# A change to a kernel

A Trainium2 kernel in Tile. Each change is traced through the code before it is run; then its result is given, and at the end why.

## The inputs

From the reference program:

~~~python
D_MODEL = 1024
BATCH = 1
SEQ = 256
DEPTH = 2
DEC_BATCH = 8
DEC_SEQ = 1
PAST_LEN = 2048
PAGE_SIZE = 128
N_EVEN = (DEPTH + 1) // 2
N_ODD = DEPTH // 2
GLA_HEADS = 4
GLA_DV = D_MODEL // 8
GLA_DK = GLA_DV // 2
GLA_RANK = 16
GLA_TAU = 16.0
GLA_CHUNK = 64
GLA_QK = GLA_HEADS * GLA_DK
GLA_V = GLA_HEADS * GLA_DV
SG_HEADS = 4
SG_CHUNK = 128
SG_WIDTH = D_MODEL // 2
SG_DH = SG_WIDTH // SG_HEADS
CONV_WIDTH = D_MODEL // 2
CONV_K = 31
CONV_BUF = CONV_K - 1
POOL_WIDTH = D_MODEL // 2
POOL_WINDOWS = (2, 4, 8, 16)
POOL_GROUPS = 4
POOL_DG = POOL_WIDTH // POOL_GROUPS
POOL_BUF = 15
D_FF = 2816
EPS = 1e-6
EVEN_IN = 2 * GLA_QK + 2 * GLA_V + GLA_RANK + 2 * SG_WIDTH
EVEN_MIX = GLA_V + SG_WIDTH
EVEN_SPLITS = (GLA_QK, 2 * GLA_QK, 2 * GLA_QK + GLA_V, 2 * GLA_QK + 2 * GLA_V,
               2 * GLA_QK + 2 * GLA_V + GLA_RANK, 2 * GLA_QK + 2 * GLA_V + GLA_RANK + SG_WIDTH)
ODD_IN = 2 * CONV_WIDTH + POOL_WIDTH
ODD_MIX = CONV_WIDTH + POOL_WIDTH
~~~

The reference program's inputs, by name, type and shape:

~~~text
x_prompt: float32 [1, 256, 1024]
x_sample: float32 [8, 1, 1024]
state_gla: float32 [1, 8, 4, 64, 128]
state_conv: float32 [1, 8, 30, 512]
state_pool: float32 [1, 8, 15, 512]
norm_g: float32 [2, 3, 1024]
ff_in: float32 [2, 2, 1024, 5632]
ff_out: float32 [2, 2, 2816, 1024]
ev_w_in: float32 [1, 1024, 2576]
ev_w_gate: float32 [1, 16, 256]
ev_b_gate: float32 [1, 256]
ev_gla_g: float32 [1, 4, 128]
ev_sg_ln_g: float32 [1, 512]
ev_sg_ln_b: float32 [1, 512]
ev_sg_w: float32 [1, 4, 128, 128]
ev_sg_b: float32 [1, 4, 128]
ev_w_out: float32 [1, 1024, 1024]
od_w_in: float32 [1, 1024, 1536]
od_conv_w: float32 [1, 31, 512]
od_conv_b: float32 [1, 512]
od_ln_g: float32 [1, 512]
od_ln_b: float32 [1, 512]
od_pool_w: float32 [1, 4, 128, 128]
od_pool_scale: float32 [1, 512]
od_w_out: float32 [1, 1024, 1024]
norm_f: float32 [1024]
~~~

## The kernel

This version passes the check below. Parts that the changes do not touch are left out, as marked.

~~~python
from contextlib import ExitStack
import numpy as np
import concourse.bacc as bacc
import concourse.bass as bass
import concourse.tile as tile
from concourse import mybir
from concourse._compat import with_exitstack
from concourse.bass_utils import run_bass_kernel_spmd
F32 = mybir.dt.float32
F32R = mybir.dt.float32r
I32 = mybir.dt.int32
AF = mybir.ActivationFunctionType
ALU = mybir.AluOpType
AX = mybir.AxisListType
PSUM = bass.MemoryType.PSUM
DRAM = bass.MemoryType.DRAM
P = 128
D = 1024
KT = D // P
SEQ = 256
NB = 8
T = SEQ + NB
# ... lines 23 to 42 left out
    return [(cols[c][0], k, cols[c][1], cols[c][2]) for c, k in col_steps(len(cols), KT, lead)]
def even_in_cols():
    w = ("ev_in",)
    cols = [(w, 1536, 16)]
    cols += [(w, 256 + P * i, P) for i in range(2)]
    cols += [(w, P * i, P) for i in range(2)]
    cols += [(w, 512 + P * i, P) for i in range(4)]
    cols += [(w, 2064 + P * i, P) for i in range(4)]
# ... lines 51 to 57 stand in the diff
    cols = pools[:POOL_FIRST]
    for i in range(4):
        cols += [(w, P * i, P), (w, 512 + P * i, P)]
    return cols + pools[POOL_FIRST:]
OUT_GROUPS = {"ev_out": ((0, 1, 2, 3, 4, 5), (6,), (7,)), "od_out": ((0, 1, 2, 4, 5, 3), (6,), (7,))}
OUT_KS = {"ev_out": ((4, 5, 6, 7), (0, 1, 2, 3)), "od_out": ((7, 6, 5, 4), (0, 1, 2, 3))}
FIRST_BLOCK, OUT_BLOCK = {"ev_out": 1, "od_out": 6}, 3
def blocks(g, n):
# ... lines 66 to 80 left out
            order += col_order(even_in_cols())
            order += out_order(("ev_out",))
        else:
            order += col_order(odd_in_cols())
            order += out_order(("od_out",))
        order += col_order(ff_in_cols(l, 1)) + ff_out_order(l, 1)
    return order
ORDER = weight_order()
# ... lines 89 to 96 stand in the diff
V_NF = 48
V_GLA = 56
V_CB = 60
V_LG = 64
V_LB = 68
V_PS = 72
V_CW = 76
V_W00 = V_CW + 4 * 31
NV = V_W00 + 4
# ... lines 106 to 110 left out
def host_consts():
    c = np.zeros((P, NC_), np.float32)
    c[:, C_ID:C_ID + P] = np.eye(P)
    s = np.arange(P)[:, None]
    t = np.arange(64)[None, :]
    s64 = s % 64
    for li, h in enumerate(LEVELS[:6]):
        same = (s64 // (2 * h)) == (t // (2 * h))
# ... lines 119 to 121 left out
    tt = np.arange(P)[None, :]
    c[:, C_TRI:C_TRI + P] = s <= tt
    for i in range(4):
        win = 2 << i
        c[:, C_CORR + 16 * i:C_CORR + 16 * (i + 1)] = win / np.minimum(np.arange(16) + 1, win)
    m = np.zeros((P, NM), np.float32)
    m[:, 0:P] = s <= tt
    for li, h in enumerate(LEVELS):
        mid = (tt // (2 * h)) * 2 * h + h
        up = (tt // h) % 2 == 1
        e = np.where(up, (s >= mid) & (s <= tt), (s > tt) & (s < mid))
# ... lines 133 to 137 left out
def trunk(ctx, tc, a, o):
    nc = tc.nc
    uses = {}
    class Buffers:
        def __init__(self, pool, bufs):
            self.pool, self.bufs, self.names = pool, bufs, {}
        def tile(self, shape, dtype, tag=None, name=None, bufs=None):
            if tag is None:
                return self.pool.tile(shape, dtype, name=name)
            n = bufs or self.bufs
            t = self.pool.tile(shape, dtype, tag=tag, name=name, bufs=n)
            names = self.names.setdefault(tag, [])
            if len(names) >= n:
                old = uses.pop(names[-n], None)
                if old:
                    uses[t.tensor.name] = [(0, P, 0, 1 << 20, max(u[4] for u in old), "free", True)]
            names.append(t.tensor.name)
            return t
    def pool(on, name, bufs=1, **kw):
        return Buffers(on.enter_context(tc.tile_pool(name=name, bufs=bufs, **kw)), bufs)
# ... lines 158 to 164 left out
    psm = pool(ctx, "psm", 4, space=PSUM)
    ps1 = pool(ctx, "ps1", 2, space=PSUM)
    ps2 = pool(ctx, "ps2", 1, space=PSUM)
# ... lines 168 to 174 left out
    vec = cst.tile([P, NV], F32, name="vec")
    nc.sync.dma_start(vec, a["vecs"])
    xall = act.tile([P, KT, T], F32, name="x")
    x = [xall[:, k, :] for k in range(KT)]
    con = cst.tile([P, NC_], F32, name="con")
    ident = con[:, C_ID:C_ID + P]
    class Clock:
        now = 0.0
        credit = 0.0
    SEM = 130.0
# ... lines 185 to 191 stand in the diff
    cur = {"slots": False, "chain": False, "rate": 300.0, "table": AF.Silu}
    DELAY = {("dve", "dve"): 127.0, ("act", "act"): 143.0, ("dve", "act"): 128.0, ("act", "dve"): 142.0,
             ("dve", "pe"): 250.0, ("act", "pe"): 260.0, ("pe", "dve"): 196.0, ("pe", "act"): 196.0,
             ("pe", "pe"): 0.0}
    TABLES = (AF.Silu, AF.Sigmoid, AF.Exp, AF.Ln, AF.Gelu_apprx_tanh)
    def width(ap):
        n = 1
# ... lines 199 to 206 left out
    def arrive(ap, at):
        name, p0, p1, lo, hi = span(ap)
        uses.setdefault(name, []).append((p0, p1, lo, hi, at, "dma", True))
# ... lines 210 to 225 left out
    def pe_run(ins, out, lhsT, rhs, cost):
        tc.keep_in_program_order(ins)
        t = Clock.now
        Clock.now = run_at("pe", t, out, (lhsT, rhs), cost)
        return Clock.now - t
    def product(out, lhsT, rhs, start, stop):
        n = width(rhs)
        if rhs.dtype == F32R:
            cost = n / 2.4 + 3.0
        else:
            cost = max(n * 4 / 2.4, 214.0) if lhsT.ap[0][1] > 64 else max(n * 4 / 2.4, 110.0)
            if lhsT.ap[0][1] == 64 and n == 64:
                cost = 40.0
        return pe_run(nc.tensor.matmul(out, lhsT=lhsT, rhs=rhs, start=start, stop=stop), out, lhsT, rhs, cost)
    def matmul(out, lhsT, rhs, start=True, stop=True):
        Clock.credit -= product(out, lhsT, rhs, start, stop)
# ... lines 242 to 247 stand in the diff
        def __init__(self, eng, key):
            self.eng, self.key = eng, key
        def __getattr__(self, name):
            f = getattr(self.eng, name)
            def call(*args, **kw):
                ins = tc.keep_in_program_order(f(*args, **kw))
                aps = [v for v in list(args) + list(kw.values()) if hasattr(v, "shape")]
# ... lines 255 to 257 left out
                if self.key == "act":
# ... lines 259 to 263 left out
                elif self.key == "pool":
# ... lines 265 to 272 left out
                E[self.key] = run_at(self.key, E[self.key], out, aps, t)
                return ins
            return call
    V, A, G = Engine(nc.vector, "dve"), Engine(nc.scalar, "act"), Engine(nc.gpsimd, "pool")
    def produce(name, at=None):
        avail[name] = Clock.now if at is None else at
    def need(*names):
        for n in names:
            while n not in avail or avail[n] > Clock.now:
                yield 50.0
# ... lines 283 to 285 left out
    def do(eng, *fs, after=0.0):
        while E[eng] > Clock.now + SLACK[eng] or after > Clock.now + 200.0:
            yield 50.0
        for f in fs:
            f()
        return E[eng] + SEM
    def until(t):
        while t > Clock.now - 50.0:
            yield 50.0
    def acquire(lock, n=1):
        while sum(t <= Clock.now for t in locks[lock]) < n:
            yield 50.0
        locks[lock].sort()
        del locks[lock][:n]
    def release(lock, at=0.0):
        if lock is not None:
            locks[lock].append(at)
    def idle():
        t = Clock.now
        Clock.credit = cur["rate"]
# ... lines 306 to 310 left out
    def take(lock):
        n = 0
        while not locks[lock]:
# ... lines 314 to 316 left out
        locks[lock].remove(min(locks[lock]))
    def slot():
        while Clock.credit <= 0.0:
            cur["slots"] = True
            yield 0.001
    def spawn(*gs):
        for g in gs:
            gens.append([g, 0.0])
# ... lines 325 to 345 left out
    def tick():
        Clock.credit = min(Clock.credit + cur["rate"], cur["rate"])
# ... lines 348 to 360 left out
    def load_chunk(issue=True):
# ... lines 362 to 365 left out
        if issue:
            tc.keep_in_program_order(nc.sync.dma_start(r[:, :n * P], a["wts"][c, :, :n * P]))
            raw_at[c] = max([Clock.now] + [u[4] for u in uses.get(r.tensor.name, ())]) + 4200.0
            arrive(r, raw_at[c])
    def split_hi(q=0, parts=1):
# ... lines 371 to 374 left out
        sl = slice(q * w, (q + 1) * w)
        A.activation(his[h][:, sl], raw[h][:, sl], AF.Copy)
# ... lines 377 to 379 left out
    def split_lo(q=0, parts=1):
# ... lines 381 to 384 left out
        sl = slice(q * w, (q + 1) * w)
# ... lines 386 to 390 left out
    def start():
# ... lines 392 to 394 left out
        at = 3650.0
        for what, i, q in (("x", 0, 2), ("w", 0, 0), ("w", 0, 1), ("x", 2, 4), ("w", 1, 0), ("x", 4, 6), ("w", 1, 1),
                           ("w", 2, 0), ("x", 6, 8), ("w", 2, 1), ("w", 3, 0), ("w", 3, 1)):
            if what == "x":
                nc.sync.dma_start(xall[:, i:q], a["xt"][:, i:q])
                arrive(xall[:, i:q], at)
            else:
                sl = slice(q * n, (q + 1) * n)
                nc.sync.dma_start(raw[i][:, sl], a["wts"][i, :, sl])
                raw_at[i] = at
                arrive(raw[i][:, sl], at)
            at += 740.0
        nc.sync.dma_start(con, a["consts"])
        arrive(con, at + 400.0)
        sqs = [tmp.tile([P, T], F32, tag="acc", name="start_acc", bufs=1)] + [tmp.tile([P, T], F32, tag=("sq", "rt", "gg", "sa")[k // 2], name=f"start_sq{k}")
                              for k in range(1, KT)]
        for what, k in (("x", 0), ("w", 0), ("x", 1), ("w", 1), ("x", 2), ("s", 1), ("w", 0), ("x", 3), ("x", 4),
                        ("w", 1), ("x", 5), ("w", 0), ("x", 6), ("s", 3), ("w", 1), ("x", 7), ("s", 5), ("s", 7)):
            if what == "x":
                g = vec[:, V_NG + k:V_NG + k + 1]
                xh[k] = part(act, f"start_xh{k}", f"xh{k}")
                xl[k] = part(act, f"start_xl{k}", f"xl{k}")
                A.activation(xh[k], x[k], AF.Copy, scale=g)
# ... lines 418 to 420 left out
            elif what == "s":
                A.activation(sqs[k], x[k], AF.Square)
# ... lines 423 to 431 left out
        cur["acc"] = [sqs[0], sqs[1]]
# ... lines 433 to 453 left out
    def wmm(ps, key, src, want, start, stop):
        if want not in avail:
            finish(want)
        xh, xl = src()
        hi, lo = next_tile(key)
# ... lines 459 to 462 left out
    def mm_psum(name):
        return psm.tile([P, 512], F32, tag="mm", name=name)
    def s1_psum(name):
        return ps1.tile([P, 512], F32, tag="s1", name=name)
# ... lines 467 to 483 left out
        V.scalar_tensor_tensor(out=t, in0=t, scalar=-10.0 / 3.0, in1=t, op0=ALU.add, op1=ALU.mult)
        V.scalar_tensor_tensor(out=y, in0=t, scalar=5.0, in1=y, op0=ALU.add, op1=ALU.mult)
        V.tensor_mul(t, y, y)
        V.scalar_tensor_tensor(out=t, in0=t, scalar=-0.0263671875, in1=v, op0=ALU.mult, op1=ALU.mult)
        V.scalar_tensor_tensor(out=y, in0=t, scalar=0.5625, in1=y, op0=ALU.add, op1=ALU.mult)
    def tok_blocks():
        return ((0, 0, P), (1, P, P), (2, 2 * P, NB))
    def bcast_cols(dst, r, col0, stride):
        for b, t0, n in tok_blocks():
            c = col0 + b * stride
            matmul(dst[:, t0:t0 + n], r[0:n, c:c + 1].to_broadcast([n, P]), ident[0:n, 0:n])
    def tok_sums(ps, src, col0, stride):
        srcs = src if isinstance(src, list) else [src]
# ... lines 497 to 507 left out
    def feed(k, gcol, name):
        h = part(act, f"{name}_xh{k}", f"xh{k}")
        l = part(act, f"{name}_xl{k}", f"xl{k}")
        g = vec[:, gcol + k:gcol + k + 1]
        t = yield from do("act", lambda: A.activation(h, x[k], AF.Copy, scale=g))
# ... lines 513 to 516 left out
    def squares(k, name):
        if k == 0:
            cur["acc"] = tmp.tile([P, T], F32, tag="acc", name=f"{name}_acc", bufs=1)
            yield from do("act", lambda: A.activation(cur["acc"], x[k], AF.Square))
        else:
            yield from acquire("sq")
            sq = tmp.tile([P, T], F32, tag="sq", name=f"{name}_sq{k}")
            t = yield from do("act", lambda: A.activation(sq, x[k], AF.Square))
# ... lines 525 to 528 left out
            t = yield from do("dve", lambda: V.tensor_add(cur["acc"], cur["acc"], sq), after=t)
# ... lines 530 to 532 left out
    def norm(name, src):
        yield from need(f"{src}_acc{KT - 1}")
        yield from acquire("s1")
        ps = s1_psum(f"{name}_ss")
        tok_sums(ps, cur["acc"], 0, 1)
        got = {}
        t = yield from do("dve", lambda: got.update(v=mean_eps(ps, 1, D, f"{name}_v")), after=Clock.now)
        release("s1", t)
        t = yield from do("dve", lambda: got.update(r=rsqrt(got["v"], 3, name)))
        yield from until(t)
        yield from acquire("s1")
        pb = s1_psum(f"{name}_pb")
        bcast_cols(pb, got["r"], 0, 1)
        rb = cur["rb"] = tmp.tile([P, T], F32, tag="rb", name=f"{name}_rb", bufs=1)
# ... lines 547 to 550 left out
    def columns(cols, evac, tag, src, lead=0):
        ps = {}
        waiting = []
        spawn_first(norm(tag, src))
        for ci, k in col_steps(len(cols), KT, lead):
            if k == 0:
                if lead and ci in (4, 5):
                    if ci == 4:
                        take("s2")
                        both = ps2.tile([P, 1024], F32, tag="s2", name=f"{tag}_c45")
# ... lines 561 to 575 left out
    def resid(m, ps, rb, gcol, name, lock="mm"):
# ... lines 577 to 595 left out
    def split_act(src, hi, lo, scale=None, after=0.0):
# ... lines 597 to 604 left out
    def swiglu(l, i, src, next_g, after=None):
        name = f"ff{l}{i}"
        with ExitStack() as on:
            gp = pool(on, f"g{l}{i}")
            if G_PAD[l, i]:
                gp.tile([P, G_PAD[l, i]], F32, name=f"{name}_pad")
# ... lines 611 to 647 left out
    def mixer_out(w, yh, yl, next_g, name):
        ps = {}
        first, second = OUT_KS[w]
        for g in OUT_GROUPS[w]:
            for ms in blocks(g, FIRST_BLOCK[w]):
                for k in first:
                    for m in ms:
                        if k == first[0] and m in (4, 5):
                            if m == 4:
                                take("s2")
                                both = ps2.tile([P, 1024], F32, tag="s2", name=f"{name}_o45")
# ... lines 659 to 672 left out
    def even_mixer(src, next_g):
        with ExitStack() as on:
# ... lines 675 to 701 left out
            w0 = ev.tile([P, 4, NB], F32, name="w0")
# ... lines 703 to 721 left out
            def gate():
# ... lines 723 to 731 left out
                both = evb.tile([P, 1024], F32, tag="big", name="gate_e")
# ... lines 733 to 779 left out
                ps = ps2.tile([P, 1024], F32, tag="s2", name=f"ex{p}{b}")
# ... lines 781 to 785 left out
                e = evb.tile([P, 8, P], F32, tag="big", name=f"e{p}{b}")
# ... lines 787 to 790 left out
                xk = evb.tile([P, 8, P], F32, tag="big", name=f"xk{p}{b}")
                xq = evb.tile([P, 8, P], F32, tag="big", name=f"xq{p}{b}")
# ... lines 793 to 801 left out
            def scores(p, b):
                yield from need(f"xk{p}{b}")
                yield from acquire("s2")
                ps = ps2.tile([P, 2, 512], F32, tag="s2", name=f"sc{p}{b}")
# ... lines 806 to 809 left out
                for lev in range(7):
                    for h2, r in halves:
                        for c in range(2):
                            cs = slice(c * 64, c * 64 + 64)
# ... lines 814 to 837 left out
            def cross(p):
                yield from need(f"xk{p}0", f"xk{p}1")
                yield from acquire("s1", 2)
                yield from slot()
                both = [s1_psum(f"cr{p}{h2}") for h2 in range(2)]
                for h2, ps in enumerate(both):
                    r = slice(h2 * 64, h2 * 64 + 64)
                    matmul(ps[:, :P], XK[p, 0][r, 7, :], XQ[p, 1][r, 0, :])
                for h2, ps in enumerate(both):
                    pb = PB[2 * p + h2] = ev.tile([P, P], F32, tag=f"pb{p}{h2}", name=f"pb{p}{h2}")
                    t = yield from do("act", lambda: A.copy(pb, ps[:, :P]), after=Clock.now)
                    release("s1", t)
                produce(f"pb{p}", t)
                yield from need(f"sc{p}0", f"sc{p}1")
                for _ in range(4):
                    release("big")
            ksE = ev.tile([P, 2, 256], F32, name="ksE")
            def suffixes():
                yield from need("la", "ktok")
                yield from acquire("s1")
                yield from slot()
                ps = s1_psum("ks")
                for b in range(2):
# ... lines 861 to 864 left out
                    for lt, bb in terms:
                        for src in (la_h, la_l):
                            matmul(ps[:, b * 256:(b + 1) * 256], lt, src[:, bb * 256:(bb + 1) * 256],
                                   n == 0, n == 2 * len(terms) - 1)
                            n += 1
                t = yield from do("act", lambda: A.activation(ksE.rearrange("p b d -> p (b d)"), ps, AF.Exp,
                                                              scale=1.0 / 16), after=Clock.now)
                release("s1", t)
# ... lines 873 to 875 left out
            def final_state():
                yield from need("ksE", "vtok0", "vtok1")
                yield from acquire("s1")
                yield from slot()
                ps = s1_psum("fs")
                for h in range(4):
                    r = slice((h % 2) * 64, (h % 2) * 64 + 64)
                    cs = slice((h // 2) * P, (h // 2 + 1) * P)
                    for b in range(2):
                        matmul(ps[r, cs], ksE[:, b, h * 64:(h + 1) * 64], vtok[b][:, h * P:(h + 1) * P], b == 0, b == 1)
                fs = ev.tile([P, 256], F32, name="fs_sb")
                t = yield from do("act", lambda: A.copy(fs, ps[:, :256]), after=Clock.now)
                release("s1", t)
                nc.gpsimd.dma_start(o["gla_p"], fs)
            def sample_load(p):
                yield from need("vtok2", "xk11")
                yield from acquire("big")
                S[p] = evb.tile([P, NB, P], F32, tag="big", name=f"S{p}")
                nc.gpsimd.dma_start(S[p], a["sgla"][:, p])
                arrive(S[p], Clock.now + 5000.0)
                produce(f"S{p}", Clock.now + 5000.0)
            def sample_state(p):
                yield from need(f"S{p}", "os")
                yield from acquire("big")
                vb = evb.tile([P, NB, P], F32, tag="big", name=f"vb{p}")
                src = vbd.rearrange("b (p h d) -> p h b d", p=2, h=2)
                for h2 in range(2):
                    nc.gpsimd.dma_start(vb[h2 * 64:(h2 + 1) * 64], src[p, h2].partition_broadcast(64))
                arrive(vb, Clock.now + 6000.0)
                yield 6000.0
                t = [0.0] * NB
                for b0 in (0, 4):
                    for b in range(b0, b0 + 4):
                        t[b] = yield from do("act", lambda: A.activation(S[p][:, b], S[p][:, b], AF.Copy,
                                                                         scale=sa[:, p * NB + b:p * NB + b + 1]))
                for b in range(NB):
                    yield from do("dve", lambda: V.scalar_tensor_tensor(
                        out=S[p][:, b], in0=vb[:, b], scalar=kT[p][:, SEQ + b:SEQ + b + 1], in1=S[p][:, b],
                        op0=ALU.mult, op1=ALU.add), after=t[b])
                release("big")
                release("big", E["dve"] + 4000.0)
                nc.gpsimd.dma_start(o["gla_s"][:, p], S[p])
            def sample_q():
                yield from need("sa", "q0", "q1", "k0", "k1")
                halves = [(p, h2, slice(h2 * 64, h2 * 64 + 64)) for p in range(2) for h2 in range(2)]
                yield from do("dve", *[lambda p=p, h2=h2, r=r: V.tensor_mul(
                    qbd[r, p, :, h2], qT[p][r, SEQ:T], sa[r, p * NB:(p + 1) * NB]) for p, h2, r in halves])
                t = yield from do("dve", *[lambda p=p, h2=h2, r=r: V.tensor_mul(
                    qk[r, p, h2, :], qT[p][r, SEQ:T], kT[p][r, SEQ:T]) for p, h2, r in halves])
# ... lines 925 to 929 left out
            def readout(p):
                yield from need(f"pt{p}0", f"pt{p}1", f"pb{p}", "vtok0", "vtok1", "vln0", "vln1", "vln2")
                oT = out_tile()
                yield from acquire("s1")
                yield from slot()
                ps = s1_psum(f"o{p}")
                for h2 in range(2):
                    h = 2 * p + h2
                    hs = slice(h * P, (h + 1) * P)
# ... lines 939 to 942 left out
                    yield from slot()
                t = yield from do("act", lambda: A.copy(oT[:, 2 * p:2 * p + 2, 0:SEQ],
                                                        ps.rearrange("p (h t) -> p h t", h=2)), after=Clock.now)
                release("s1", t)
                produce(f"o{p}", t)
            def readout_sample():
                yield from need("S0", "S1", "qs", "vln0", "vln1", "vln2", "v3")
                oT = out_tile()
                yield from acquire("s1")
                ps = s1_psum("os")
                yield from slot()
                matmul(ps[:, 32:64], mat[:, 9 * P:10 * P].bitcast(F32), qk.rearrange("p a h b -> p (a h b)"))
                for p in range(2):
                    for b in range(NB):
                        yield from slot()
                        c = (p * NB + b) * 2
                        matmul(ps[:, c:c + 2], S[p][:, b, :], qbd[:, p, b, :])
                t = yield from do("dve", *[lambda h=h: V.tensor_mul(
                    oT[:, h, SEQ:T], vT[h][:, SEQ:T], ps[:, 32 + h * NB:32 + (h + 1) * NB]) for h in range(4)],
                    *[lambda p=p: V.tensor_add(
                        oT[:, 2 * p:2 * p + 2, SEQ:T], oT[:, 2 * p:2 * p + 2, SEQ:T],
                        ps[:, p * 16:(p + 1) * 16].rearrange("p (b h) -> p h b", h=2)) for p in range(2)],
                    after=Clock.now)
                release("s1", t)
                produce("os", t)
            def onorm():
                yield from need("os")
                sq = []
                for h in range(4):
                    yield from need(f"o{h // 2}")
# ... lines 973 to 975 left out
                    t = yield from do("act", lambda: A.activation(sq[h], osum["o"][:, h], AF.Square))
                yield from until(t)
                yield from acquire("s1")
                yield from slot()
                ps = s1_psum("osum")
                for h in range(4):
                    quarter(ps[32 * h:32 * h + 32, :T], mat[:, 9 * P:9 * P + 32].bitcast(F32), sq[h], True, True, h)
# ... lines 983 to 987 left out
                release("s1", t)
# ... lines 989 to 993 left out
            def oscale(h):
                yield from need("or", f"r{h}")
                oT = osum["o"]
                t = yield from do("dve", lambda: V.scalar_tensor_tensor(
                    out=oT[:, h], in0=oT[:, h], scalar=vec[:, V_GLA + h:V_GLA + h + 1], in1=rT[h],
                    op0=ALU.mult, op1=ALU.mult))
                produce(f"og{h}", t)
            def out_parts(name, i0, *after):
                yield from need(*after)
                yield from acquire("big", 2)
                hi = evb.tile([P, 4, T], F32R, tag="big", name=f"{name}h")
                lo = evb.tile([P, 4, T], F32R, tag="big", name=f"{name}l")
# ... lines 1006 to 1008 left out
            def oout(p):
                yield from need(f"og{2 * p}", f"og{2 * p + 1}", "oa")
                yield from acquire("s1", 2)
                yield from slot()
                pbs = []
                for h in (2 * p, 2 * p + 1):
                    q = slice(32 * h, 32 * h + 32)
                    pbs.append((h, s1_psum(f"ob{h}")))
                    matmul(pbs[-1][1][:, :T], ident[q, 32 * h:32 * h + 1].to_broadcast([32, P]), osum["r"][q])
# ... lines 1018 to 1020 left out
                for h, pb in pbs:
# ... lines 1022 to 1024 left out
                    release("s1", t)
                    spawn(osplit(h, m, t))
# ... lines 1027 to 1030 left out
            def lnorm():
# ... lines 1032 to 1041 left out
                for b, _, n in tok_blocks():
                    yield from need(f"vln{b}")
# ... lines 1044 to 1057 left out
            def mixed(h):
                yield from need("ln", f"u{h}", "ob")
                hs = slice(h * P, (h + 1) * P)
                yield from acquire("s1")
                yield from slot()
                ps = s1_psum(f"mx{h}")
                for b in range(2):
                    matmul(ps[:, b * P:(b + 1) * P], vln[b][:, hs], wst[:, h, :])
                matmul(ps[:, SEQ:T], vln[2][:, hs], w0[:, h, :])
                yield from acquire("oo")
                m = ev2.tile([P, T], F32, tag="oo", name=f"mxt{h}")
                t = yield from do("dve", lambda: V.tensor_add(
                    m[:, 0:SEQ].rearrange("p (b t) -> p b t", b=2), ps[:, 0:SEQ].rearrange("p (b t) -> p b t", b=2),
                    sgb[:, h, :].unsqueeze(1).to_broadcast([P, 2, P])),
                    lambda: V.tensor_scalar(m[:, SEQ:T], ps[:, SEQ:T], sgb[:, h, 0:1], None, op0=ALU.add),
                    lambda: V.tensor_mul(m, m, uT[h]), after=Clock.now)
                release("s1", t)
# ... lines 1075 to 1077 left out
            def to_dram():
                yield from need("vtok2")
                nc.gpsimd.dma_start(vbd, vtok[2])
                produce("vbd")
            def scaled(dst, src):
                t = yield from do("dve", lambda: V.tensor_mul(dst, src, cur["rb"]))
                release("mm")
                return t
            def evac(ci, ps):
                rb = cur["rb"]
                src = ps[:, :T]
                if ci == 0:
                    t = yield from do("dve", lambda: V.tensor_mul(zT[0:16, :], ps[0:16, :T], rb[0:16]))
                    release("mm")
                    produce("z", t)
                elif ci < 3:
                    t = yield from scaled(kT[ci - 1], src)
                    produce(f"k{ci - 1}", t)
                elif ci < 5:
                    p = ci - 3
                    t = yield from do("dve", lambda: V.scalar_tensor_tensor(
                        out=qT[p], in0=src, scalar=64 ** -0.5, in1=rb, op0=ALU.mult, op1=ALU.mult))
                    release("mm")
                    produce(f"q{p}", t)
                elif ci < 9:
                    h = ci - 5
                    vT[h] = ev.tile([P, T], F32, tag=f"vg{h}", name=f"vT{h}")
                    t = yield from scaled(vT[h], src)
                    produce(f"v{h}", t)
                elif ci < 13:
                    h = ci - 9
                    t = yield from scaled(gv[:, h], src)
                    yield from need("ex11", "exks")
                    t = yield from do("act", lambda: A.activation(gv[:, h], gv[:, h], AF.Gelu_apprx_tanh), after=t)
                    produce(f"g{h}", t)
                elif ci < 17:
                    h = ci - 13
                    t = yield from scaled(uT[h], src)
                    yield from need("ex11", "exks")
                    t = yield from do("act", lambda: A.activation(uT[h], uT[h], AF.Gelu_apprx_tanh), after=t)
                    produce(f"u{h}", t)
                else:
                    h = ci - 17
                    t = yield from scaled(rT[h], src)
                    t = yield from do("act", lambda: A.activation(rT[h], rT[h], AF.Silu), after=t)
# ... lines 1123 to 1125 left out
            spawn(gate())
            for p in range(2):
                spawn(exponents(p, 0), exponents(p, 1), scores(p, 0), scores(p, 1), cross(p))
            spawn(k_tok(), suffixes())
            spawn(*[tok_layout(vtok[b], vT, b, vs, f"vtok{b}") for b in (2, 0, 1)], to_dram())
            spawn(sample_q(), sample_load(0), sample_load(1))
            spawn(*[tok_layout(vln[b][0:tok_blocks()[b][2]], [gv[:, i] for i in range(4)], b, gs, f"vln{b}") for b in range(3)])
            spawn(lnorm(), readout_sample(), readout(0), readout(1), onorm(), final_state())
            spawn(out_parts("ob", 4, "S0", "S1"), out_parts("oa", 0, "or"), *[mixed(h) for h in range(4)])
            for p in range(2):
                spawn(oscale(2 * p), oscale(2 * p + 1), oout(p))
            spawn(sample_state(0), sample_state(1))
# ... lines 1138 to 1148 stand in the diff
            xs = od.tile([P, 4, NB, 16], F32, name="xs")
            nc.gpsimd.dma_start(xs, a["spool"])
            pw = od.tile([P, 4, P], F32, name="pw")
            nc.gpsimd.dma_start(pw, a["poolw"])
            for i in range(4):
                nc.gpsimd.memset(gp[i][:, 0:30], 0.0)
                nc.gpsimd.memset(gp[i][:, 30 + SEQ:], 0.0)
                nc.gpsimd.memset(xp[i][:, 0:15], 0.0)
            cv = [od.tile([P, T], F32, name=f"cv{i}") for i in range(4)]
            oneN = od.tile([P, P], F32, name="oneN")
            nc.gpsimd.memset(oneN, 1.0 / 512)
            yh, yl = [None] * 8, [None] * 8
# ... lines 1161 to 1184 stand in the diff
                        out, src = late.pop(0)
                        tc.keep_in_program_order(nc.gpsimd.dma_start(out, src))
                        n += 1
# ... lines 1188 to 1205 stand in the diff
                pr = od2.tile([P, NB, 31], F32, tag="pr", name=f"pr{i}")
                V.tensor_mul(pr, gs[:, i], vec[:, w0:w0 + 31].unsqueeze(1).to_broadcast([P, NB, 31]))
                V.tensor_reduce(out=cv[i][:, SEQ:T], in_=pr, op=ALU.add, axis=AX.X)
                V.tensor_scalar(cv[i][:, SEQ:T], cv[i][:, SEQ:T], vec[:, V_CB + i:V_CB + i + 1], None, op0=ALU.add)
            def pooled(i, rb, ps):
                win = 2 << i
                yield from do("dve", lambda: V.tensor_mul(xp[i][:, 15:15 + SEQ], ps[:, 0:SEQ], rb[:, 0:SEQ]),
                              lambda: V.tensor_mul(xs[:, i, :, 15], ps[:, SEQ:T], rb[:, SEQ:T]))
                late.append((o["pool_p"][:, i], xp[i][:, SEQ:SEQ + 15]))
                if i == 0:
                    late.append((o["pool_s"], xs))
                release("mm")
                yield from acquire("pool")
                yield from acquire("pd")
                pd = pds[i] = od2.tile([P, T], F32, tag="pd", name=f"pd{i}")
                s, n = xp[i], 1
                while n < win:
                    w = od.tile([P, 15 + SEQ], F32, tag=f"pw{n % 3}", name=f"pw{i}_{n}")
                    yield from do("dve", lambda: V.tensor_add(w[:, 2 * n - 1:], s[:, 2 * n - 1:],
                                                              s[:, n - 1:15 + SEQ - n]))
                    s, n = w, 2 * n
                ss = sml.tile([P, NB], F32, tag="pss", name=f"pss{i}")
                t = yield from do(
                    "dve",
                    lambda: V.tensor_mul(s[:, 15:31], s[:, 15:31], con[:, C_CORR + 16 * i:C_CORR + 16 * (i + 1)]),
                    lambda: V.scalar_tensor_tensor(out=pd[:, 0:SEQ], in0=s[:, 15:15 + SEQ], scalar=1.0 / win,
                                                   in1=xp[i][:, 15:15 + SEQ], op0=ALU.mult, op1=ALU.subtract),
                    lambda: V.tensor_reduce(out=ss, in_=xs[:, i, :, 16 - win:16], op=ALU.add, axis=AX.X),
                    lambda: V.scalar_tensor_tensor(out=pd[:, SEQ:T], in0=ss, scalar=1.0 / win, in1=xs[:, i, :, 15],
# ... lines 1235 to 1237 left out
            def pool_mm(i):
                yield from need(f"pd{i}")
                yield from acquire("s1")
                yield from slot()
                pp = s1_psum(f"pp{i}")
                matmul(pp[:, :T], pw[:, i, :], pds[i])
                release("pd")
                t = yield from split_act(pp[:, :T], yh[4 + i], yl[4 + i], scale=vec[:, V_PS + i:V_PS + i + 1],
                                         after=Clock.now)
                release("s1", t)
                produce(f"od_y{4 + i}", t)
            def evac(ci, ps):
                rb = cur["rb"]
                ci -= POOL_FIRST
                if 0 <= ci < 8:
                    i = ci // 2
                    if ci % 2 == 0:
                        yield from acquire("ta")
                        keep[i] = tmp.tile([P, T], F32, tag="ta", name=f"ga{i}")
                        t = yield from do("dve", lambda: V.tensor_mul(keep[i], ps[:, :T], rb))
                        release("mm")
                        produce(f"ga{i}", t)
                    else:
                        yield from need(f"ga{i}")
                        yield from acquire("sa")
                        yield from acquire("gg")
                        g = tmp.tile([P, T], F32, tag="sa", name=f"gt{i}")
                        t = yield from do("dve", lambda: V.tensor_mul(g, ps[:, :T], rb))
# ... lines 1266 to 1273 stand in the diff
                                          after=t)
                        release("ta")
                        release("gg")
                        produce(f"glu{i}", t)
                        yield from until(t)
                        late.append((o["conv_p"][:, i], gp[i][:, SEQ:SEQ + 30]))
                        yield from do("dve", lambda: conv_sample(i))
                        if i == 3:
                            late.append((o["conv_s"], gs))
                else:
                    yield from pooled(3 - POOL_FIRST - ci if ci < 0 else 11 - POOL_FIRST - ci, rb, ps)
            def mean():
                yield from need("cd0", "cd1", "cd2")
                yield from acquire("rt")
                some = tmp.tile([P, T], F32, tag="rt", name="cvsum")
                t = yield from do("dve", lambda: V.tensor_add(some, cv[0], cv[1]),
                                  lambda: V.tensor_add(some, some, cv[2]))
                yield from until(t)
                yield from need("cd3")
                yield from acquire("s1")
                mu = s1_psum("mu")
                matmul(mu[:, :T], oneN, some, True, False)
                matmul(mu[:, :T], oneN, cv[3], False, True)
                release("rt")
                t = yield from do("dve", *[lambda i=i: V.tensor_sub(cv[i], cv[i], mu[:, :T]) for i in range(4)],
                                  after=Clock.now)
                release("s1", t)
                yield from acquire("sq", 2)
                yield from acquire("rt", 2)
                sq = [tmp.tile([P, T], F32, tag=("sq", "rt")[i // 2], name=f"csq{i}") for i in range(4)]
                t = yield from do("act", *[lambda i=i: A.activation(sq[i], cv[i], AF.Square) for i in range(4)])
                t = yield from do("dve", lambda: V.tensor_add(sq[0], sq[0], sq[1]),
                                  lambda: V.tensor_add(sq[2], sq[2], sq[3]),
                                  lambda: V.tensor_add(sq[0], sq[0], sq[2]))
                yield from until(t)
                yield from acquire("s1")
                vs = s1_psum("cvar")
                tok_sums(vs, sq[0], 0, 1)
                for lock in ("sq", "sq", "rt", "rt"):
                    release(lock)
                got = {}
                t = yield from do("dve", lambda: got.update(v=mean_eps(vs, 1, 512, "cvv")), after=Clock.now)
                release("s1", t)
                t = yield from do("dve", lambda: got.update(r=rsqrt(got["v"], 3, "cv")))
                yield from until(t)
                yield from acquire("s1")
                pb = s1_psum("cvb")
                bcast_cols(pb, got["r"], 0, 1)
                for i in range(4):
                    yield from acquire("ta")
                    c = tmp.tile([P, T], F32, tag="ta", name=f"cn{i}")
                    t = yield from do("dve", lambda: V.tensor_mul(c, cv[i], pb[:, :T]), after=Clock.now)
                    spawn(silu(i, c, t))
                release("s1", t)
            def silu(i, c, t):
                yield from acquire("gg")
                s = tmp.tile([P, T], F32, tag="gg", name=f"cs{i}")
                t = yield from do("act", lambda: A.activation(s, c, AF.Silu, scale=vec[:, V_LG + i:V_LG + i + 1],
                                                              bias=vec[:, V_LB + i:V_LB + i + 1]), after=t)
                release("ta")
# ... lines 1334 to 1340 stand in the diff
    for i in range(WARM):
        wp = s1_psum(f"warm{i}")
        matmul(wp[:, :256], warm[:, :P], warm)
    start()
    swiglu(0, 0, "start", V_NG + 8)
# ... lines 1346 to 1369 stand in the diff
        def scaled(m):
            yield from need(f"ff11n_x{m}")
            yield from do("act", lambda: A.activation(yt[:, m], x[m], AF.Copy, scale=vec[:, V_NF + m:V_NF + m + 1]))
            produce(f"yt{m}")
        got = {}
        def first_sums():
            yield from need(f"ff11n_acc{KT - 2}")
            yield from acquire("s1")
            yield from slot()
            ps = s1_psum("fin_s6")
            tok_sums(ps, cur["acc"], 0, 1)
            t = yield from do("dve", lambda: got.update(v=mean_eps(ps, 1, D, "fin_v")), after=Clock.now)
            release("s1", t)
        spawn(first_sums())
        swiglu(1, 1, "odn", None, after=scaled)
        v6 = got["v"]
        ps = s1_psum("fin_ss")
# ... lines 1387 to 1390 left out
        V.scalar_tensor_tensor(out=v6[:, 0:2], in0=ps[:, 0:2], scalar=1.0 / D, in1=v6[:, 0:2], op0=ALU.mult, op1=ALU.add)
        V.scalar_tensor_tensor(out=v6[0:NB, 2:3], in0=ps[0:NB, 2:3], scalar=1.0 / D, in1=v6[0:NB, 2:3],
                               op0=ALU.mult, op1=ALU.add)
# ... lines 1394 to 1396 left out
        pb = s1_psum("fin_pb")
        bcast_cols(pb, r, 0, 1)
        finish(*[f"yt{m}" for m in range(KT)])
        for m, n, q in ((0, 1, nc.sync), (1, 1, nc.scalar), (2, 2, nc.sync), (4, 2, nc.scalar), (6, 2, nc.sync)):
            V.tensor_mul(yt[:, m:m + n], yt[:, m:m + n], pb[:, :T].unsqueeze(1).to_broadcast([P, n, T]))
            q.dma_start(o["y"][:, m:m + n], yt[:, m:m + n])
def pack_inputs(inp):
    f = {k: np.asarray(v) for k, v in inp.items()}
# ... lines 1405 to 1410 left out
    wts = np.zeros((NCHUNK, P, CT, P), np.float32)
    for n, (w, k, c0, nc_) in enumerate(ORDER):
        wts[n // CT, :, n % CT, :nc_] = mats[w][k * P:(k + 1) * P, c0:c0 + nc_]
    def cols(v):
        return v.reshape(-1, P).T
    vec = np.zeros((P, NV), np.float32)
    vec[:, V_NG:V_NG + 48] = cols(f["norm_g"])
    vec[:, V_NF:V_NF + 8] = cols(f["norm_f"])
    vec[:, V_GLA:V_GLA + 4] = cols(f["ev_gla_g"])
    vec[:, V_CB:V_CB + 4] = cols(f["od_conv_b"])
    vec[:, V_LG:V_LG + 4] = cols(f["od_ln_g"])
    vec[:, V_LB:V_LB + 4] = cols(f["od_ln_b"])
    vec[:, V_PS:V_PS + 4] = cols(f["od_pool_scale"])
    vec[:, V_CW:V_CW + 124] = f["od_conv_w"][0].reshape(31, 4, P).transpose(2, 1, 0).reshape(P, 124)
    vec[:, V_W00:V_W00 + 4] = f["ev_sg_w"][0, :, 0, 0][None, :]
    xt = np.concatenate([f["x_prompt"][0], f["x_sample"][:, 0]], axis=0)
# ... lines 1427 to 1436 stand in the diff
        "wts": wts.reshape(NCHUNK, P, CT * P),
        "vecs": vec,
        "xt": xt.T.reshape(KT, P, T).transpose(1, 0, 2),
        "consts": consts,
        "mats": m,
        "wgate": np.concatenate([f["ev_w_gate"][0], f["ev_b_gate"]], axis=0),
        "sgla": f["state_gla"][0].reshape(NB, 2, 2, 64, P).transpose(2, 3, 1, 0, 4).reshape(P, 2, NB, P),
        "lnrows": np.concatenate([f["ev_sg_ln_g"], f["ev_sg_ln_b"]], axis=0),
        "sgb": f["ev_sg_b"][0],
# ... lines 1446 to 1452 stand in the diff
OUTS = {
    "y": (P, KT, T),
    "gla_p": (P, 256),
    "gla_s": (P, 2, NB, P),
    "sgv_p": (P, 512),
    "sgv_s": (NB, 512),
    "conv_p": (P, 4, 30),
# ... lines 1460 to 1463 left out
def unpack(r):
    y = r["y"].transpose(2, 1, 0).reshape(T, D)
    gp = r["gla_p"].reshape(2, 64, 2, P).transpose(2, 0, 1, 3).reshape(4, 64, P)
    gs = r["gla_s"].reshape(2, 64, 2, NB, P).transpose(3, 2, 0, 1, 4).reshape(NB, 4, 64, P)
    out = (
        y[:SEQ][None],
        y[SEQ:T][:, None],
        gp[None, None],
# ... lines 1472 to 1474 left out
        r["conv_p"].transpose(2, 1, 0).reshape(30, 512)[None, None],
        r["conv_s"][..., 1:].transpose(2, 3, 1, 0).reshape(NB, 30, 512)[None],
        r["pool_p"].transpose(2, 1, 0).reshape(15, 512)[None, None],
        r["pool_s"][..., 1:].transpose(2, 3, 1, 0).reshape(NB, 15, 512)[None],
    )
    return tuple(np.ascontiguousarray(v) for v in out)
# ... lines 1481 to 1489 left out
~~~

## The check

Each version is built for the chip and then run in the instruction-level simulator with its race detector on. The run must end, and the outputs must be finite and agree with the reference within bounds. A version can fail by a data race, a semaphore race, a deadlock, NaN or inf, wrong values, a read of memory that it has not written, or a refusal by the build. The simulator fills memory that was never written with NaN and refuses most reads of bytes that still belong to an earlier tile. Tile gives a tile its slot at its first write; tiles of one tag take their slots in the order in which the code first writes them, while other ready work may be reordered; a deadlock over slots is found when the kernel is built.

## Change 1, to the kernel above

~~~diff
--- before.py
+++ after.py
@@ -51,7 +51,7 @@
     cols += [(w, 1552 + P * i, P) for i in range(4)]
     cols += [(w, 1024 + P * i, P) for i in range(4)]
     return cols
-POOL_FIRST = 2
+POOL_FIRST = 1
 def odd_in_cols():
     w = ("od_in",)
     pools = [(w, 1024 + P * i, P) for i in (3, 2, 1, 0)]
@@ -89,8 +89,7 @@
 NTILE = len(ORDER)
 NHALF = NTILE // HT
 NCHUNK = (NTILE + CT - 1) // CT
-TAPS, QUADS = 31, 8
-WIN = 4 * (QUADS - 1) + SEQ
+TAPS = 31
 G_PAD = {(0, 0): 48, (0, 1): 16, (1, 0): 16, (1, 1): 48}
 WARM = 5
 V_NG = 0
@@ -185,7 +184,7 @@
     SLACK = {"dve": 400.0, "act": 400.0}
     E = {"dve": 0.0, "act": 0.0, "pool": 0.0}
     gens, avail = [], {}
-    locks = {"s1": [0.0] * 2, "s2": [0.0], "mm": [0.0] * 4, "rr": [0.0] * 4, "pool": [0.0], "big": [0.0] * 6,
+    locks = {"s1": [0.0] * 2, "s2": [0.0], "mm": [0.0] * 4, "rr": [0.0] * 2, "pool": [0.0], "big": [0.0] * 6,
              "msk": [0.0], "pr": [0.0] * 2}
     for t in ("ta", "sa", "gg", "rt", "sq", "oo", "osq", "pds", "pd"):
         locks[t] = [0.0] * 2
@@ -242,6 +241,8 @@
     def quarter(out, lhsT, rhs, start, stop, j):
         cost = 27.0 if j else SEQ * 4 / 2.4 + 3.0
         Clock.credit -= pe_run(nc.tensor.matmul(out, lhsT=lhsT, rhs=rhs, start=start, stop=stop), out, lhsT, rhs, cost)
+    def sixteenth(out, lhsT, rhs, start, stop):
+        Clock.credit -= pe_run(nc.tensor.matmul(out, lhsT=lhsT, rhs=rhs, start=start, stop=stop), out, lhsT, rhs, 29.0)
     def transpose(out, src):
         Clock.credit -= pe_run(nc.tensor.transpose(out, src, ident), out, src, ident, 107.0)
     class Engine:
@@ -1138,11 +1139,10 @@
             columns(even_in_cols(), evac, "evin", src)
             finish(*[f"ev_y{i}" for i in OUT_KS["ev_out"][0]])
             mixer_out("ev_out", yh, yl, next_g, "ev")
-    def odd_mixer(src, next_g, dg):
+    def odd_mixer(src, next_g, dg, eye):
         with ExitStack() as on:
-            od, od2, odd = pool(on, "od"), pool(on, "od2", 2), pool(on, "odd", space=DRAM)
+            od, od2 = pool(on, "od"), pool(on, "od2", 2)
             gp = [od.tile([P, 32 + SEQ], F32, name=f"gp{i}") for i in range(4)]
-            gd = [odd.tile([P, 32 + SEQ], F32, name=f"gd{i}") for i in range(4)]
             gs = od.tile([P, 4, NB, 31], F32, name="gs")
             nc.gpsimd.dma_start(gs, a["sconv"])
             xp = [od.tile([P, 15 + SEQ], F32, name=f"xp{i}") for i in range(4)]
@@ -1161,24 +1161,9 @@
             od.tile([P, 16], F32, name="od_pad")
             for i in range(8):
                 yh[i], yl[i] = part(od, f"oyh{i}"), part(od, f"oyl{i}")
-            keep, shifted, pds = {}, {}, {}
-            TO_DRAM, SHIFT = 3500.0, 10600.0
+            keep, pds = {}, {}
             late = []
-            def shifts(i):
-                yield from need(f"glu{i}")
-                tc.keep_in_program_order(nc.gpsimd.dma_start(gd[i], gp[i]))
-                t = Clock.now
-                yield from acquire("rr")
-                yield from until(t + TO_DRAM)
-                rr = shifted[i] = od2.tile([P, 4, WIN], F32, tag="rr", name=f"rr{i}", bufs=4)
-                for s in range(4):
-                    tc.keep_in_program_order(nc.gpsimd.dma_start(
-                        rr[32 * s:32 * s + 32], gd[i].rearrange("(j c) t -> c j t", c=32)[:, :, s:s + WIN]))
-                arrive(rr, t + SHIFT)
-                produce(f"shift{i}", t + SHIFT)
-                produce(f"asked{i}")
             def outputs():
-                yield from need("asked3")
                 n = 0
                 while n < 10:
                     if late:
@@ -1188,18 +1173,39 @@
                     else:
                         yield 50.0
             def conv(i):
-                yield from need(f"shift{i}", "glu_in")
+                yield from need(f"glu{i}")
                 yield from acquire("s2")
-                ps = ps2.tile([P, 1024], F32, tag="s2", name=f"conv{i}")
-                for q in range(QUADS):
-                    for j in range(4):
-                        quarter(ps[32 * j:32 * j + 32, 0:SEQ], dg[i][:, q, j], shifted[i][:, j, 4 * q:4 * q + SEQ],
-                                q == 0, q == QUADS - 1, j)
+                yield from acquire("s1", 2)
+                yield from acquire("rr")
+                yield from slot()
+                both = ps2.tile([P, 2, 512], F32, tag="s2", name=f"conv{i}")
+                ps = [both[:, 0], both[:, 1], s1_psum(f"convc{i}"), s1_psum(f"convd{i}")]
+                for q in range(0, TAPS, 4):
+                    for s in range(4):
+                        for j in range(4):
+                            n = (j + s) % 4
+                            if q + n < TAPS:
+                                r = slice(32 * j, 32 * j + 32)
+                                sixteenth(ps[j][32 * n:32 * n + 32, 0:SEQ], dg[i][r, q + n], gp[i][r, q + n:q + n + SEQ],
+                                          q == 0, q + n + 4 >= TAPS)
+                rr = od2.tile([P, 4, SEQ], F32, tag="rr", name=f"rr{i}")
+                t = yield from do("act", lambda: A.copy(rr[:, 2], ps[2][:, 0:SEQ]),
+                                  lambda: A.copy(rr[:, 3], ps[3][:, 0:SEQ]), after=Clock.now)
+                release("s1", t)
+                release("s1", t)
+                t = yield from do("act", lambda: A.copy(rr[:, 0:2], both[:, :, 0:SEQ]))
+                release("s2", t)
+                yield from until(t)
+                yield from acquire("s1")
+                yield from slot()
+                cs = s1_psum(f"cs{i}")
+                for j in range(4):
+                    quarter(cs[32 * j:32 * j + 32, 0:SEQ], eye, rr[:, j], True, True, j)
                 release("rr")
                 acc = cv[i][:, 0:SEQ]
-                t = yield from do("act", lambda: A.activation(acc, ps[:, 0:SEQ], AF.Identity,
+                t = yield from do("act", lambda: A.activation(acc, cs[:, 0:SEQ], AF.Identity,
                                                               bias=vec[:, V_CB + i:V_CB + i + 1]), after=Clock.now)
-                release("s2", t)
+                release("s1", t)
                 produce(f"cd{i}", t)
             def conv_sample(i):
                 w0 = V_CW + 31 * i
@@ -1266,8 +1272,6 @@
                         release("mm")
                         s = tmp.tile([P, T], F32, tag="gg", name=f"sg{i}")
                         t = yield from do("act", lambda: A.activation(s, g, AF.Sigmoid), after=t)
-                        if i == 3:
-                            produce("glu_in")
                         release("sa")
                         t = yield from do("dve", lambda: V.tensor_mul(gp[i][:, 30:30 + SEQ], keep[i][:, :SEQ], s[:, :SEQ]),
                                           lambda: V.tensor_mul(gs[:, i, :, 30], keep[i][:, SEQ:T], s[:, SEQ:T]),
@@ -1334,7 +1338,7 @@
                 t = yield from split_act(s, yh[i], yl[i], after=t)
                 release("gg")
                 produce(f"od_y{i}", t)
-            spawn(*[shifts(i) for i in range(4)], outputs(), mean(), *[pool_mm(i) for i in (3, 2, 1, 0)],
+            spawn(outputs(), mean(), *[pool_mm(i) for i in (3, 2, 1, 0)],
                   *[conv(i) for i in range(4)])
             columns(odd_in_cols(), evac, "odin", src)
             mixer_out("od_out", yh, yl, next_g, "od")
@@ -1346,24 +1350,24 @@
     even_mixer("ff00n", V_NG + 16)
     with ExitStack() as on:
         dgp = pool(on, "dg")
-        cw = dgp.tile([P, 4 * QUADS * 4 + 32], F32, name="cw")
-        nc.gpsimd.dma_start(cw, a["convw"])
-        n = QUADS * 4
-        dg = [dgp.tile([P, QUADS, 4, 32], F32, name=f"dg{i}") for i in range(4)]
+        eye = dgp.tile([P, 32], F32, name="eye")
+        nc.gpsimd.dma_start(eye, a["eye"])
+        dg = [dgp.tile([P, TAPS, 32], F32, name=f"dg{i}") for i in range(4)]
         def side():
             yield 5000.0
-            eye = cw[:, 4 * n:].unsqueeze(1).to_broadcast([P, 16, 32])
             for i in range(4):
-                for q in range(0, QUADS, 4):
+                for q, n in ((0, 16), (16, TAPS - 16)):
                     yield 3500.0
-                    w = cw[:, i * n + 4 * q:i * n + 4 * q + 16].unsqueeze(2).to_broadcast([P, 16, 32])
-                    yield from do("dve", lambda: V.tensor_mul(dg[i][:, q:q + 4].rearrange("p q j c -> p (q j) c"), eye, w))
+                    w0 = V_CW + TAPS * i + q
+                    w = vec[:, w0:w0 + n].unsqueeze(2).to_broadcast([P, n, 32])
+                    yield from do("dve", lambda: V.tensor_mul(dg[i][:, q:q + n],
+                                                              eye.unsqueeze(1).to_broadcast([P, n, 32]), w))
             produce("diag")
         spawn(side())
         swiglu(0, 1, "evn", V_NG + 24)
         swiglu(1, 0, "ff01n", V_NG + 32)
         finish("diag")
-        odd_mixer("ff10n", V_NG + 40, dg)
+        odd_mixer("ff10n", V_NG + 40, dg, eye)
     with ExitStack() as on:
         fin = pool(on, "fin")
         yt = fin.tile([P, KT, T], F32, name="yt")
@@ -1427,10 +1431,6 @@
     consts, m = host_consts()
     sconv = np.zeros((P, 4, NB, 31), np.float32)
     sconv[..., :30] = f["state_conv"][0].reshape(NB, 30, 4, P).transpose(3, 2, 0, 1)
-    taps = np.zeros((4 * QUADS, 4, 4, 32), np.float32)
-    taps[:TAPS] = f["od_conv_w"][0].reshape(TAPS, 4, 4, 32)
-    taps = taps.reshape(QUADS, 4, 4, 4, 32).transpose(1, 4, 2, 0, 3).reshape(P, 4 * QUADS * 4)
-    convw = np.concatenate([taps, np.tile(np.eye(32, dtype=np.float32), (4, 1))], axis=1)
     spool = np.zeros((P, 4, NB, 16), np.float32)
     spool[..., :15] = f["state_pool"][0].reshape(NB, 15, 4, P).transpose(3, 2, 0, 1)
     arrays = {
@@ -1446,7 +1446,7 @@
         "sgwt": f["ev_sg_w"][0].transpose(2, 0, 1),
         "sconv": sconv,
         "spool": spool,
-        "convw": convw,
+        "eye": np.tile(np.eye(32, dtype=np.float32), (4, 1)),
         "poolw": f["od_pool_w"][0].transpose(1, 0, 2),
     }
     return {k: np.ascontiguousarray(v) for k, v in arrays.items()}
~~~

### Trace

1. Hunks in order.
- `POOL_FIRST` 2 → 1: order of the 12 `od_in` columns and the index passed to `pooled`.
- `QUADS` and `WIN` removed.
- Lock `rr` 4 → 2.
- New `sixteenth`: a plain matmul with cost 29.
- `odd_mixer` gains `eye`; DRAM pool `odd` and `gd` removed.
- `shifts` removed with `shift{i}` and `asked{i}`; `outputs` loses `need("asked3")`.
- `conv` rewritten: `both` [P,2,512] (tag `s2`), two `s1` tiles, `rr` [P,4,256], a third `s1` tile `cs{i}`.
- `glu_in` removed; spawn list drops `shifts`.
- `eye` [P,32], `dg` [P,31,32] built from `vec`.
- Host: `convw` replaced by `eye`.

2. Does the column order still map to the right pool? `cols` = pool 3, eight GLU columns, pools 2, 1, 0. After `ci -= POOL_FIRST`, raw 0 gives −1 and `3 - 1 + 1` = 3. Raw 9, 10, 11 give 8, 9, 10 and `11 - 1 - ci` = 2, 1, 0. `ORDER` uses the same `odd_in_cols()`, so the weight packing follows.

3. Is `dg` fully written with the right taps? `vec[:, V_CW:V_CW + 124]` is laid out [p, i, tap] by `transpose(2, 1, 0)`. `side` writes taps 0:16 and 16:31. For i=0, columns 76:92 and 92:107 are read. For i=3, w0 = 169 and 185, ending at 200 = `V_W00`. `eye[p, c]` is 1 when p mod 32 = c, written by `dma_start(eye, a["eye"])` before `side` is spawned. So `dg[i][p, tap, c]` = w[p, tap] at c = p mod 32. Both VectorE inputs start at partition 0, one quadrant. `finish("diag")` precedes `odd_mixer`. The lines that declare `a` are left out.

4. Conv loop by hand, q = 0, 4, …, 28, `n = (j + s) % 4`.
- q=0, s=0: (j,n) = (0,0), (1,1), (2,2), (3,3); taps 0 to 3; start.
- q=0, s=1: (0,1), (1,2), (2,3), (3,0); start. Over s = 0..3 each of the 16 pairs occurs once.
- q=12: taps 12 to 15; 15+4 = 19 < 31, neither flag.
- q=24: n=3 is tap 27, 27+4 ≥ 31, stop; n=2 gives 30, no stop.
- q=28: n=0,1,2 are taps 28, 29, 30 with stop; tap 31 is skipped.
That is 7·16 + 12 = 124 = 31·4 matmuls, each group with one start and one stop. The furthest read is `gp[i][r, 30:286]` in a 288-wide tile. Columns 0:30 come from the memset and 30:286 from the GLU `tensor_mul`, which precedes `produce(f"glu{i}")`.

5. Values. `ps[j][32n+c, t]` = Σ_q w[32j+c, q+n]·gp[32j+c, q+n+t]. `rr[:, j]` is `ps[j]`: j=0,1 through `A.copy(rr[:, 0:2], both[:, :, 0:SEQ])`, j=2,3 through the two single copies. `quarter` contracts 128 partitions against `eye`, so `cs[32j+c, t]` sums over the four n, covering all 31 taps for channel 32j+c. The bias is added once. All four quadrants × columns 0:256 of each bank are written before the copies read them, and all of `rr` before `quarter`.

6. Can one start wipe another group's bits? The Trainium skill (PSUM — Partial Sum Buffer) states that a first matmul clears bits over its bank × the quadrants it writes, and that groups in different quadrants are independent. Group (j,n) owns bank `ps[j]`, quadrant n, alone. In `cs`, four single-matmul groups take quadrants 0 to 3.

7. Can two row tiles meet in one bank? The same page warns that different row tiles must not write one bank at once. Row tile j (partitions 32j:32j+32 of `dg` and `gp`) writes only `ps[j]`. `both[:, 0]` and `both[:, 1]` are each 512 fp32 = 2048 B, so they are adjacent, separate banks; `convc` and `convd` are separate tiles. Within a bank only the column tile changes. `cs` reuses an `s1` slot after ScalarE has read the earlier tile, and Tile's release orders that. The `cs` matmuls all span 128 rows.

8. Operand legality. `lhsT` [32,32] and `rhs` [32,256] start at the same partition 32j, and the output starts at 32n. The Trainium skill (TensorE: Matmul & The Clock Gate) allows starts 0/32/64/96 and measures 4×4 packing into four banks × four partition slices, which is this layout. N = 256 fits a bank. ScalarE writes SBUF from fp32 PSUM. PSUM stays at 4 + 2 + 2 = 8 banks, with `both` at 4096 B like the other `s2` tiles. SBUF shrinks: `rr` goes from 4×4544 B to 2×4096 B, `dg` from 4096 B to 3968 B each.

9. Can the locks close a cycle? `conv` takes `s2`, two `s1`, then `rr`; later, holding only `rr`, it takes one `s1`. A cycle needs conv(i) and conv(i+1) both holding `rr` and waiting for `s1`, while conv(i+2) holds both `s1`. Conv(i+1) releases its two `s1` at t1 and `s2` at a later t2, one further ScalarE copy on. Conv(i) polls `acquire("s1")` every 50 and takes one at t1, before conv(i+2) can have `s2`. If `pool_mm` takes those units first, each comes back singly, and conv(i), needing one and spawned earlier, is served ahead of a request for two. Conv(i) then runs `release("rr")` with no further lock. Counts balance per call: `s1` 3 and 3, `s2` 1 and 1, `rr` 1 and 1, and the two `rr` units match the two buffers of `od2`.

10. Can `mixer_out` take `s2` before conv(3)? `take("s2")` comes at k=7, m=4, and the second ks (0..3) need `od_y0..3`, which need `cd3`. Conv(3) now needs only `glu3`, from raw column 8. Three columns of eight k-steps follow, about 24×300 = 7200 of credit at `rate`. The GLU chain is three engine steps, and conv(2) costs 124×29 ≈ 3600 plus its copies. Conv(3) reaches `s2` inside that window. The release in `mixer_out` and the body of `tick` are left out.

11. Removed waits. `asked3` only delayed `outputs`. Each `late.append` follows the emitted write of its source: `conv_p` after `until(t)`, `pool_p` after the `xp` write, `pool_s` at i=0 (the last pool column), `conv_s` at i=3 (the last GLU column). The count is 4+1+4+1 = 10, matching `n < 10`. `glu_in` and `shift{i}` were needed only by the old `conv`, among the printed lines.

12. Slots and names. Each `s1`, `s2` or `rr` tile is created after the lock release that follows its predecessor's last emitted reader, so every slot wait points backwards in program order. The name `cs{i}` is also used by `silu` for an SBUF tile in another pool; the Trainium skill does not say how names are resolved, and the printed code ties no data to the name beyond the timing model in `uses`.

13. Weighing. No step reached a fault that is certain. What remains possible is a build-time stall on `s2` (step 10, a matter of timing margin), then a refusal over names or tile positions. The riskiest new access is sixteen 32×32 tiles writing PSUM concurrently, closed by `ps[j][32 * n:32 * n + 32, 0:SEQ]` with `r = slice(32 * j, 32 * j + 32)`: one bank per row tile, one quadrant per group. The version is expected to pass.

Verdict before the run: it passes the check (chance of passing: 80 in 100).

### Result

The version passed the check. It also gave the right result on a Trainium2 chip.

## Why change 1 passed

A near version failed with a data race:

~~~text
PsumBankConflict: PSUM bank conflict (core 0): PE WRITE(conv0_9277) and the earlier PE WRITE(conv0_9277) both use PSUM bank 6, partitions 32-63, and nothing orders them: the earlier instruction is PE instruction #5857 and engine PE is only synchronized with PE instructions through #5842. PSUM collision: two Tensor Engine matmuls from different row tiles (stationary operands at SBUF partitions 0 and 32, tiling mode 32x32) write the same PSUM bank quadrant (partitions 32-63 and 32-63) without ordering. The PE array runs different row tiles of one tiling mode concurrently; on trn2 this is NRT error 1004 (PSUM_COLLISION) at 4 or more fp32 columns per matmul and silently wrong sums at 1-2 columns [cut]
~~~

From that version to this one:

~~~diff
--- before.py
+++ after.py
@@ -1176,16 +1176,23 @@
                 yield from need(f"glu{i}")
                 yield from acquire("s2")
-                yield from slot()
-                ps = ps2.tile([P, 4, SEQ], F32, tag="s2", name=f"conv{i}")
-                pairs = [(j, (j + s) % 4) for s in range(4) for j in range(4)]
+                yield from acquire("s1", 2)
+                yield from acquire("rr")
+                yield from slot()
+                both = ps2.tile([P, 2, 512], F32, tag="s2", name=f"conv{i}")
+                ps = [both[:, 0], both[:, 1], s1_psum(f"convc{i}"), s1_psum(f"convd{i}")]
                 for q in range(0, TAPS, 4):
-                    for j, n in pairs if q else sorted(pairs, key=lambda v: v[0] % 2):
-                        if q + n < TAPS:
-                            r = slice(32 * j, 32 * j + 32)
-                            sixteenth(ps[32 * n:32 * n + 32, j, :], dg[i][r, q + n], gp[i][r, q + n:q + n + SEQ],
-                                      q == 0 and j % 2 == 0, q + n + 4 >= TAPS)
-                yield from acquire("rr")
+                    for s in range(4):
+                        for j in range(4):
+                            n = (j + s) % 4
+                            if q + n < TAPS:
+                                r = slice(32 * j, 32 * j + 32)
+                                sixteenth(ps[j][32 * n:32 * n + 32, 0:SEQ], dg[i][r, q + n], gp[i][r, q + n:q + n + SEQ],
+                                          q == 0, q + n + 4 >= TAPS)
                 rr = od2.tile([P, 4, SEQ], F32, tag="rr", name=f"rr{i}")
-                t = yield from do("act", lambda: A.copy(rr, ps), after=Clock.now)
+                t = yield from do("act", lambda: A.copy(rr[:, 2], ps[2][:, 0:SEQ]),
+                                  lambda: A.copy(rr[:, 3], ps[3][:, 0:SEQ]), after=Clock.now)
+                release("s1", t)
+                release("s1", t)
+                t = yield from do("act", lambda: A.copy(rr[:, 0:2], both[:, :, 0:SEQ]))
                 release("s2", t)
                 yield from until(t)
~~~

The riskiest place is the sixteen 32×32 matmuls that `conv` issues per step of q (twelve at q = 28). The Trainium skill (PSUM — Partial Sum Buffer) states that different row tiles must not write one bank at once and that column tiles may share a bank. The line `ps = [both[:, 0], both[:, 1], s1_psum(f"convc{i}"), s1_psum(f"convd{i}")]` gives row tile j a bank of its own: `both` is [P, 2, 512], so each half is one 2 KiB bank. Inside a bank only n changes, and each group owns one quadrant, so `q == 0` may start all sixteen.

The near version used `ps2.tile([P, 4, SEQ], F32, ...)`. With 256 fp32 per j, j=0 and j=1 shared one bank, and j=2 and j=3 the other. Its message names stationary operands at partitions 0 and 32, both writing partitions 32-63 of bank 6: j=0 and j=1, each with n=1. With the pairs sorted at q=0, these are likely (0,1) and then (1,1), the first odd-j matmul. The message gives the same rule as the skill page and names error 1004 on trn2.

The trace in hindsight. The forecast was right. Step 7 decided it: row tile j "writes only `ps[j]`", four separate banks; step 6 closed the start flags. The count of step 4 holds: 7·16 + 12 = 124. Step 3 rested on the left-out declaration of `a`. Steps 9 and 10 rested on left-out scheduler lines, and the 7200 of step 10 was an estimate. The result settles the stall on `s2`, the lock cycle, the repeated name `cs{i}` and the tile positions for this version.

To carry over. When a change splits a matmul into 32-row tiles, work out in bytes which PSUM bank each row tile's output falls in: two outputs of 256 fp32 columns side by side share one 2 KiB bank. Row tiles of one tiling mode that write the same quadrant without ordering each need a bank of their own, while column tiles may share one by quadrant.
